# A change to a kernel

A Trainium2 kernel in Tile. Each change is traced through the code before it is run; then its result is given, and at the end why.

## The inputs

From the reference program:

~~~python
D_MODEL = 1024
BATCH = 1
SEQ = 1024
DEPTH = 1
HEAD_DIM = 64
ATTN_WIDTH = D_MODEL // 2
N_ATTN_HEADS = ATTN_WIDTH // HEAD_DIM
N_KV_HEADS = 2
GQA_GROUP = N_ATTN_HEADS // N_KV_HEADS
KV_WIDTH = N_KV_HEADS * HEAD_DIM
N_BRANCH = 3
MLP_WIDTH = D_MODEL - ATTN_WIDTH
MLP_GROUP_DIM = 64
N_MLP_GROUPS = MLP_WIDTH // MLP_GROUP_DIM
MIX_WIDTH = ATTN_WIDTH + MLP_WIDTH
IN_SIZES = (ATTN_WIDTH, KV_WIDTH, KV_WIDTH, KV_WIDTH, KV_WIDTH, KV_WIDTH, KV_WIDTH,
            N_BRANCH * N_ATTN_HEADS, MLP_WIDTH, MLP_WIDTH)
IN_WIDTH = sum(IN_SIZES)
CMP_LEN = 32
CMP_STRIDE = 16
CMP_HIDDEN = 256
SLC_LEN = 64
SLC_TOPK = 16
WINDOW = 512
QBLK = 64
CHUNK = 128
D_FF = -(-8 * D_MODEL // (3 * 256)) * 256
ALPHA = (2.0 * DEPTH) ** 0.25
BETA = (8.0 * DEPTH) ** -0.25
LN_EPS = 1e-5
NEG = -1e30
FORCED_SCORE = 1e6
kernel_name = "hymba_nsa_gmlp_deepnorm_adaln"
_first_inputs = setup_inputs
_narrow_inputs = setup_inputs
~~~

The reference program's inputs, by name, type and shape:

~~~text
x: float32 [1, 1024, 1024]
c: float32 [1, 1024]
w_ada: float32 [1, 1024, 6144]
b_ada: float32 [1, 6144]
w_in: float32 [1, 1024, 2328]
cmp_pos: float32 [1, 2, 32, 64]
cmp_w1: float32 [1, 2, 2048, 256]
cmp_w2: float32 [1, 2, 256, 64]
vn_g: float32 [1, 512]
vn_b: float32 [1, 512]
w_s: float32 [1, 8, 128, 128]
b_s: float32 [1, 8, 128]
out_g: float32 [1, 1024]
w_o: float32 [1, 1024, 1024]
ln1_g: float32 [1, 1024]
ln1_b: float32 [1, 1024]
w1: float32 [1, 1024, 2816]
w3: float32 [1, 1024, 2816]
w2: float32 [1, 2816, 1024]
ln2_g: float32 [1, 1024]
ln2_b: float32 [1, 1024]
~~~

## The kernel

This version passes the check below.

~~~python
from contextlib import ExitStack
import concourse.bass as bass
import concourse.tile as tile
from concourse import mybir
from concourse.masks import make_identity
from concourse._compat import with_exitstack
F32 = mybir.dt.float32
F32R = mybir.dt.float32r
AF = mybir.ActivationFunctionType
ALU = mybir.AluOpType
AX = mybir.AxisListType.X
PSUM = bass.MemoryType.PSUM
MULT, ADD, SUB = ALU.mult, ALU.add, ALU.subtract
S = 1024
D = 1024
NT = 8
NK = 8
NH = 8
FF = 2816
NF = FF // 128
ALPHA = 2.0 ** 0.25
EPS = 1e-5
BIG = 4.0e32
SLOPE = [2.0 ** -(h + 1) for h in range(NH)]
OFF = {"q": 0, "kc": 512, "vc": 640, "ksl": 768, "vsl": 896, "kwn": 1024, "vwn": 1152, "gt": 1280, "u": 1304, "v": 1816}
NOSYNC = mybir.DependencyInfo(mybir.DependencyClass.NoSync, mybir.DependencyReason.DATA)
NB, NR = 41, 4
PMAX, LEAD, TL = 10, 60.0, 2
WO = {(1, 0): 4}
PEVERY, NPT = 1000, 6
GR = ((0, 1), (1, 1), (2, 1), (3, 1), (4, 2), (6, 2))
W1, W2, NBEF, LATE = range(2), range(2, 4), (0, 1, 2), 0
EO, ES = 6, 1
UA, BG, PK, EW = 5, 0, (2, 2, 2, 2, 2, 2, 2, 2), "V"
def f(ap):
    return ap.bitcast(F32)
@with_exitstack
def hymba_kernel(ctx, tc, x, c, w_ada, b_ada, w_in, cmp_pos, cmp_w1, cmp_w2, vn_g, vn_b, w_s, b_s,
                 out_g, w_o, ln1_g, ln1_b, w1, w3, w2, ln2_g, ln2_b, out, dbg=None):
    nc = tc.nc
    x, out = x[0], out[0]
    w_ada, w_in, w_o, w1, w3, w2 = w_ada[0], w_in[0], w_o[0], w1[0], w3[0], w2[0]
    V_, P_, A_ = nc.vector, nc.gpsimd, nc.scalar
    dma = nc.sync.dma_start
    cst = ctx.enter_context(tc.tile_pool(name="cst", bufs=1))
    blk = ctx.enter_context(tc.tile_pool(name="blk", bufs=1))
    sml = ctx.enter_context(tc.tile_pool(name="sml", bufs=2))
    pss = ctx.enter_context(tc.tile_pool(name="pss", bufs=2, space=PSUM))
    psg = ctx.enter_context(tc.tile_pool(name="psg", bufs=4, space=PSUM))
    cnt, lasth, lastp = [0], [], []
    marks = []
    def nm_(p):
        cnt[0] += 1
        return f"{p}{cnt[0]}"
    def B(nm="b", dt=F32):
        return blk.tile([128, 1024], dt, tag="b", name=nm_(nm), bufs=NB)
    def RAW(nm="raw"):
        return blk.tile([128, 1024], F32, tag="raw", name=nm_(nm), bufs=NR)
    def H2(dt=F32, tag="h2"):
        return sml.tile([128, 512], dt, tag=tag, name=nm_(tag), bufs=NPT if tag == "pt" else 4)
    def G(nm="g"):
        return psg.tile([128, 512], F32, tag="g", name=nm_(nm), bufs=3)
    def S2(nm="s"):
        return pss.tile([128, 2, 512], F32, tag="s", name=nm_(nm))
    def order(a, b):
        tc.add_manual_dep(a.ins, b.ins.name, NOSYNC, reason="order")
        return a
    def load(o, i, la=4):
        d = dma(o, i)
        if len(marks) >= la:
            order(d, marks[-la])
        return d
    def mm3(o, lh, rh, start, stop, after=None):
        a = nc.tensor.matmul(o, lh[0], rh[0], start=start, stop=False)
        if after is not None:
            order(a, after)
        nc.tensor.matmul(o, lh[0], rh[1], start=False, stop=False)
        r = nc.tensor.matmul(o, lh[1], rh[0], start=False, stop=stop)
        if stop:
            marks.append(r)
    def rnd(e, o, i):
        if e == "A":
            A_.activation(o, i, AF.Copy)
        elif e == "P":
            P_.tensor_scalar(o, i, 1.0, 0.0, MULT, ADD)
        else:
            V_.tensor_copy(o, i)
    def sub(o, i, h):
        return V_.tensor_tensor(o, i, f(h), SUB)
    def g64(ap):
        return ap.rearrange("p (g d) -> p g d", d=64)
    def bc64(ap, n):
        return ap.unsqueeze(2).to_broadcast([128, n, 64])
    ident = cst.tile([128, 128], F32, name="ident")
    make_identity(nc, ident)
    ones = cst.tile([128, 128], F32, name="ones")
    V_.memset(ones, 1.0)
    mhalf = cst.tile([128, 1], F32, name="mhalf")
    V_.memset(mhalf, -0.5)
    def rstd(o, v, n, scale):
        V_.tensor_scalar(o, v, scale, EPS, MULT, ADD)
        lastp[:] = [P_.tensor_tensor(o, o, mhalf.to_broadcast([128, n]), ALU.pow)]
    def trans4(p, src):
        for j in range(4):
            nc.tensor.transpose(out=p[:, j * 128:(j + 1) * 128], in_=src(j), identity=ident)
    seq = [None]
    def dseq(o, i):
        d = dma(o, i)
        if seq[0] is not None:
            order(d, seq[0])
        seq[0] = d
    rows = B("rows")
    dseq(rows[0:8, 0:128], c.rearrange("o (k p) -> (o k) p", p=128))
    pc = G("pc")
    nc.tensor.transpose(out=pc[:, 0:8], in_=rows[0:8, 0:128], identity=ident[0:8, 0:8])
    ccol = cst.tile([128, 8], F32, name="ccol")
    V_.tensor_copy(ccol, pc[:, 0:8])
    cact = cst.tile([128, 8], F32, name="cact")
    A_.activation(cact, ccol, AF.Tanh, scale=0.5)
    V_.scalar_tensor_tensor(cact, cact, 1.0, ccol, ADD, MULT)
    V_.tensor_scalar(cact, cact, 0.5, None, MULT)
    adat, xt = {}, []
    def load_ada(q, n):
        for k4 in range(0, NK, 4 // n):
            t = B("ada")
            tv = t.rearrange("p (k a n) -> p k a n", k=4 // n, a=2)
            for a in range(2):
                dseq(tv[:, :, a, :], w_ada[k4 * 128:(k4 + 4 // n) * 128, a * 1024 + q * 128:a * 1024 + (q + n) * 128]
                     .rearrange("(k p) n -> p k n", p=128))
            for k in range(4 // n):
                adat[q, k4 + k] = t[:, k * 256 * n:(k + 1) * 256 * n]
    def load_x(hf, j):
        xb = B("x")
        dseq(xb.rearrange("p (t n) -> p t n", t=4),
             x[hf * 512:(hf + 1) * 512, j * 256:(j + 1) * 256].rearrange("(t p) n -> p t n", p=128))
        xt.append(xb)
    def split(raw, eh="A", el="V", n=1024):
        h, l = B("wH", F32R)[:, :n], B("wL", F32R)[:, :n]
        rnd(eh, h, raw)
        if el == "P":
            P_.tensor_tensor(l, raw, f(h), SUB)
        else:
            sub(l, raw, h)
        return h, l
    wvr, wkr, wv, wkc = [], [], [], []
    def load_wv(k2):
        wvr.append(B("wvr"))
        dseq(wvr[k2].rearrange("p (k n) -> p k n", k=2),
             w_in[k2 * 256:(k2 + 1) * 256, OFF["v"]:OFF["v"] + 512].rearrange("(k p) n -> p k n", p=128))
    def load_wkc(k2):
        wkr.append(RAW("wkr")[:, 0:512])
        dseq(wkr[k2].rearrange("p (k n) -> p k n", k=2),
             w_in[k2 * 256:(k2 + 1) * 256, OFF["kc"]:OFF["kc"] + 256].rearrange("(k p) n -> p k n", p=128))
    def split_start(q):
        if q % 2 == 0:
            h, l = split(wvr[q // 2], "A", EW)
            for i in range(2):
                wv.append((h[:, i * 512:(i + 1) * 512], l[:, i * 512:(i + 1) * 512]))
            h, l = split(wkr[q // 2], "A", EW, 512)
            for i in range(2):
                wkc.append((h[:, i * 256:(i + 1) * 256], l[:, i * 256:(i + 1) * 256]))
    for q, n in GR:
        load_ada(q, n)
        if q % 2 == 0:
            load_x(0, q // 2)
        if q == 0:
            dseq(rows[0:48, 128:256], b_ada.rearrange("o (k p) -> (o k) p", p=128))
            for i, v in enumerate((ln1_g, ln1_b, out_g)):
                dseq(rows[i * 8:8 + i * 8, 256:384], v.rearrange("o (k p) -> (o k) p", p=128))
            dseq(rows[24:32, 256:384], b_s[0])
            for i in range(2):
                dseq(rows[0:64, 384 + i * 64:448 + i * 64], cmp_pos[0].rearrange("a l d -> (a l) d"))
        if q % 2 == 0:
            load_wv(q // 2)
            load_wkc(q // 2)
    for j in range(4):
        load_x(1, j)
    cols = cst.tile([128, 80], F32, name="cols")
    pc = G("pc")
    nc.tensor.transpose(out=pc[:, 0:48], in_=rows[0:48, 128:256], identity=ident[0:48, 0:48])
    nc.tensor.transpose(out=pc[:, 48:80], in_=rows[0:32, 256:384], identity=ident[0:32, 0:32])
    nc.tensor.transpose(out=pc[:, 80:144], in_=rows[0:64, 384:512], identity=ident[0:64, 0:64])
    posT = cst.tile([128, 64], F32, name="posT")
    V_.tensor_copy(cols, pc[:, 0:80])
    V_.tensor_copy(posT, pc[:, 80:144])
    bcol, l1g, l1b, og, bs = cols[:, 0:48], cols[:, 48:56], cols[:, 56:64], cols[:, 64:72], cols[:, 72:80]
    mod = cst.tile([128, 4, 8], F32, name="mod")
    def ada_fma(acc, w, k, k0=0):
        if k == k0:
            V_.tensor_scalar(acc, w, cact[:, k:k + 1], None, MULT)
        else:
            V_.scalar_tensor_tensor(acc, w, cact[:, k:k + 1], acc, MULT, ADD)
    def ada_cols(acc, m, j0, c0, n):
        r = sml.tile([128, 2, n], F32, name="adr")
        p = [G("pm") for _ in range(n // 2)] or [G("pm")]
        for a in range(2):
            for i in range(n):
                z = a * n + i
                nc.tensor.transpose(out=p[z // 4][:, z % 4 * 128:(z % 4 + 1) * 128], in_=acc[:, a, i * 128:(i + 1) * 128], identity=ident)
        for z, pp in enumerate(p):
            w = min(2 * n, 4)
            V_.tensor_reduce(out=r.rearrange("p a i -> p (a i)")[:, z * 4:z * 4 + w],
                             in_=pp[:, 0:w * 128].rearrange("p (i q) -> p i q", q=128), op=ADD, axis=AX)
        for a in range(2):
            j = j0 + a
            V_.scalar_tensor_tensor(mod[:, m + a, c0:c0 + n], r[:, a, :], float(a), bcol[:, j * 8 + c0:j * 8 + c0 + n], ADD, ADD)
    def affine_split(p, sc, sh, h, l, e="V"):
        t = H2()
        A_.activation(h, p, AF.Identity, scale=sc, bias=sh)
        if e == "V":
            A_.activation(t, p, AF.Identity, scale=sc, bias=sh)
        else:
            V_.tensor_scalar(t, p, sc, sh, MULT, ADD)
        if e == "P":
            lasth[:] = [P_.tensor_tensor(l, t, f(h), SUB)]
        else:
            lasth[:] = [sub(l, t, h)]
    hH = [B("hH", F32R) for _ in range(NK)]
    hL = [B("hL", F32R) for _ in range(NK)]
    def make_t(k, hf):
        p = G("pt")
        trans4(p, lambda j: xt[hf * 4 + k // 2][:, j * 256 + k % 2 * 128:j * 256 + (k % 2 + 1) * 128])
        return p
    def make_h(k, hf, p):
        cs = slice(hf * 512, hf * 512 + 512)
        affine_split(p, mod[:, 1, k:k + 1], mod[:, 0, k:k + 1], hH[k][:, cs], hL[k][:, cs], "P" if hf else "V")
    def OT(nm="ot"):
        return psg.tile([128, 512], F32, tag="ot", name=nm_(nm), bufs=1)
    def start_mm(k, hf, ts=range(4), kc=True):
        for t in ts:
            sl = slice(hf * 512 + t * 128, hf * 512 + (t + 1) * 128)
            mm3(acc4[t // 2][:, t % 2, :], (hH[k][:, sl], hL[k][:, sl]), wv[k], k == 0, k == NK - 1)
        for a in range(2 if kc else 0):
            wk = [w[:, a * 128:(a + 1) * 128] for w in wkc[k]]
            cs = slice(hf * 512, hf * 512 + 512)
            mm3(acck[a], wk, (hH[k][:, cs], hL[k][:, cs]), k == 0, k == NK - 1)
    def split_w_ws(src, views, small=False):
        raw = RAW()
        rv = raw.rearrange("p (k n) -> p k n", k=NK)
        for (s0, n, d0) in views:
            load(rv[:, :, d0:d0 + n], src[:, s0:s0 + n].rearrange("(k p) n -> p k n", p=128))
        if small:
            r = []
            for a in range(2):
                h, l = H2(F32R, "pt"), H2(F32R, "pt")
                rnd("A", h, raw[:, a * 512:(a + 1) * 512])
                sub(l, raw[:, a * 512:(a + 1) * 512], h)
                r += [(h[:, k * 128:(k + 1) * 128], l[:, k * 128:(k + 1) * 128]) for k in range(4)]
            return r
        h, l = split(raw)
        return [(h[:, k * 128:(k + 1) * 128], l[:, k * 128:(k + 1) * 128]) for k in range(NK)]
    def split_w_ts(src, views, n, per, la=4):
        res = []
        for k0 in range(0, NK, per):
            m = min(per, NK - k0)
            raw = RAW()
            for (s0, w, d0) in views:
                load(raw[:, :per * n].rearrange("p (k n) -> p k n", n=n)[:, :m, d0:d0 + w],
                     src[k0 * 128:(k0 + m) * 128, s0:s0 + w].rearrange("(k p) n -> p k n", p=128), la)
            h, l = B("wH", F32R), B("wL", F32R)
            rnd("A", h[:, :m * n], raw[:, :m * n])
            sub(l[:, :m * n], raw[:, :m * n], h[:, :m * n])
            for i in range(m):
                res.append((h[:, i * n:(i + 1) * n], l[:, i * n:(i + 1) * n]))
        return res
    def proj_ts(t, w, o):
        sl = slice(t * 128, (t + 1) * 128)
        for k in range(NK):
            mm3(o, (hH[k][:, sl], hL[k][:, sl]), w[k], k == 0, k == NK - 1)
    def proj_ws(w, hf, o):
        cs = slice(hf * 512, hf * 512 + 512)
        for k in range(NK):
            mm3(o, w[k], (hH[k][:, cs], hL[k][:, cs]), k == 0, k == NK - 1)
    acc4 = [S2("pv0") for i in range(2)]
    acck = [OT("pkc"), G("pvc")]
    prev = []
    for q, n in GR:
        split_start(q)
        aq, ap_ = H2()[:, 0:n * 256], H2()[:, 0:n * 256]
        P_.tensor_scalar(ap_, adat[q, 0], cact[:, 0:1], 0.0, MULT, ADD)
        for k in range(1, PK[q]):
            tp = H2()[:, 0:n * 256]
            P_.tensor_scalar(tp, adat[q, k], cact[:, k:k + 1], 0.0, MULT, ADD)
            P_.tensor_tensor(ap_, ap_, tp, ADD)
        for k in range(PK[q], NK):
            ada_fma(aq, adat[q, k], k, PK[q])
        V_.tensor_tensor(aq, aq, ap_, ADD)
        pt = [make_t(q, 0)]
        w = [(k, r, r == W2) for k in prev for r in (W1, W2)]
        nb = NBEF[len(prev)]
        for k, r, kc in w[:nb]:
            start_mm(k, 0, r, kc)
        ada_cols(aq.rearrange("p (a n) -> p a n", a=2), 0, 0, q, n)
        if n == 2 and not LATE:
            pt.append(make_t(q + 1, 0))
        make_h(q, 0, pt[0])
        m = nb + (len(w) - nb) // 2
        for k, r, kc in w[nb:m]:
            start_mm(k, 0, r, kc)
        if n == 2 and LATE:
            pt.append(make_t(q + 1, 0))
        for k, r, kc in w[m:]:
            start_mm(k, 0, r, kc)
        if n == 2:
            make_h(q + 1, 0, pt[1])
        prev = list(range(q, q + n))
    for k in prev:
        start_mm(k, 0)
    kT = [B("kT") for _ in range(2)]
    vn = [None] * 4
    def v_gelu(t, o):
        if t % 2 == 0:
            vn[t // 2] = B("vn")
        A_.activation(vn[t // 2][:, (t % 2) * 512:(t % 2) * 512 + 512], o, AF.Gelu_apprx_tanh)
    def norm_v(pairs):
        st = [sml.tile([128, 32], F32, name="st") for _ in pairs]
        for i, t2 in enumerate(pairs):
            a = yield
            order(V_.tensor_reduce(out=st[i][:, 0:16], in_=g64(vn[t2]), op=ADD, axis=AX), a)
            V_.tensor_scalar(st[i][:, 0:16], st[i][:, 0:16], 1.0 / 64, None, MULT)
            a = yield
            order(V_.tensor_tensor(g64(vn[t2]), g64(vn[t2]), bc64(st[i][:, 0:16], 16), SUB), a)
        for i, t2 in enumerate(pairs):
            sq = B("sq")
            A_.activation(sq, vn[t2], AF.Square)
            a = yield
            order(V_.tensor_reduce(out=st[i][:, 16:32], in_=g64(sq), op=ADD, axis=AX), a)
            rstd(st[i][:, 16:32], st[i][:, 16:32], 16, 1.0 / 64)
        for i, t2 in enumerate(pairs):
            gv, g2 = vn[t2], vn[t2].rearrange("p (n d) -> p n d", n=2)
            a = yield
            order(V_.tensor_tensor(g64(gv), g64(gv), bc64(st[i][:, 16:32], 16), MULT), a)
            a = yield
            order(V_.tensor_tensor(g2, g2, vng.unsqueeze(1).to_broadcast([128, 2, 512]), MULT), a)
            a = yield
            order(V_.tensor_tensor(g2, g2, vnb.unsqueeze(1).to_broadcast([128, 2, 512]), ADD), a)
    def advance(gen, after, n):
        for _ in range(n):
            try:
                gen.send(after)
            except StopIteration:
                return
    for hf in range(2):
        if hf:
            wu = split_w_ts(w_in, [(OFF["u"], 512, 0)], 512, 2, 5)
            acc4 = [S2("pv0") for i in range(2)]
            acck = [OT("pkc"), G("pvc")]
            pt = make_t(0, 1)
            for k in range(NK):
                make_h(k, 1, pt)
                if k < NK - 1:
                    pt = make_t(k + 1, 1)
                start_mm(k, 1)
        for a in range(2):
            rnd("VA"[a], kT[a][:, hf * 512:hf * 512 + 512], acck[a])
        for t in range(4):
            v_gelu(hf * 4 + t, acc4[t // 2][:, t % 2, :])
        if hf == 0:
            vngb = B("vngb")
            vng, vnb = vngb[:, 0:512], vngb[:, 512:1024]
            dma(vng, vn_g[0:1].to_broadcast([128, 512]))
            dma(vnb, vn_b[0:1].to_broadcast([128, 512]))
    ws_raw = B("ws")
    wsv = ws_raw.rearrange("p (g s) -> p g s", g=8)
    dma(wsv, w_s[0].rearrange("g t s -> t g s"))
    bgs = [[]]
    def bgstep(n=1):
        for _ in range(n):
            for q in bgs:
                if q:
                    q.pop(0)()
    def lazy(nm):
        c_ = []
        def get():
            if not c_:
                c_.append(B(nm))
            return c_[0]
        return get
    def ada_tiles(src, acc, bias=None):
        def one(k):
            t = RAW("ada")
            for a in range(2):
                load(t[:, a * 512:(a + 1) * 512], src(k, a), 3)
            if k == 0 and bias is not None:
                P_.memset(acc(), 0.0)
                load(acc()[0:1], bias, 3)
                V_.scalar_tensor_tensor(acc(), t, cact[:, 0:1], acc(), MULT, ADD)
            else:
                ada_fma(acc(), t, k)
        for k in range(NK):
            bgs[0].append(lambda k=k: one(k))
        for _ in range(3):
            bgs[0].append(lambda: None)
    rowt = {}
    def ada_row(j, nm):
        acc = lazy("acc")
        ada_tiles(lambda k, a: w_ada[k * 128:(k + 1) * 128, j * 1024 + a * 512:j * 1024 + (a + 1) * 512], acc,
                  b_ada[0:1, j * 1024:(j + 1) * 1024])
        def fin():
            o = rowt[nm] = B(nm)
            for hf in range(2):
                p = G("pr")
                nc.tensor.matmul(p, ones, acc()[:, hf * 512:hf * 512 + 512], start=True, stop=True)
                V_.tensor_scalar(o[:, hf * 512:hf * 512 + 512], p, 1.0, None, ADD)
        bgs[0].append(fin)
    ada_row(2, "g1r")
    for hf in range(2):
        acc_ = lazy("acc")
        ada_tiles(lambda k, a, hf=hf: w_ada[k * 128:(k + 1) * 128, (3 + a) * 1024 + hf * 512:(3 + a) * 1024 + (hf + 1) * 512], acc_)
        bgs[0].append(lambda hf=hf, acc_=acc_: ada_cols(acc_().rearrange("p (a n) -> p a n", a=2), 2, 3, hf * 4, 4))
    A2 = cst.tile([128, 8], F32, name="A2")
    B2 = cst.tile([128, 8], F32, name="B2")
    def fin_ab():
        V_.tensor_tensor(A2, l1g, mod[:, 3, :], MULT)
        V_.tensor_tensor(B2, l1b, mod[:, 3, :], MULT)
        V_.tensor_tensor(B2, B2, mod[:, 2, :], ADD)
    bgs[0].append(fin_ab)
    kcH = cst.tile([128, 2, 64], F32R, name="kcH")
    kcL = cst.tile([128, 2, 64], F32R, name="kcL")
    vcm = [cst.tile([128, 128], F32R, name=f"vcm{i}") for i in range(2)]
    cmps = {}
    def cmp_blk(a, q):
        bb = cmps[a, q] = B("blk")
        bv = bb.rearrange("p (l v n) -> p l v n", l=8, v=2)
        V_.memset(bv[:, :, :, 63:64], 0.0)
        for lp in range(2):
            for kv in range(2):
                base = kT[a][kv * 64:kv * 64 + 64, q * 16 + lp:q * 16 + lp + 1]
                iv = bass.AP(tensor=base.tensor, offset=base.offset, ap=[list(base.ap[0]), [2, 8], [16, 63]])
                pv = posT[kv * 64:kv * 64 + 64, a * 32 + q * 16 + lp:a * 32 + q * 16 + lp + 15:2].unsqueeze(2).to_broadcast([64, 8, 63])
                o = bv[lp * 64:lp * 64 + 64, :, kv, 0:63]
                (V_ if kv or lp else P_).tensor_tensor(o, iv, pv, ADD)
    def cmp_mm(a, q, l4):
        if q == 0 and l4 == 0:
            cmps[a] = OT("hid")
        raw = RAW()
        r0 = (q * 8 + l4) * 128
        load(raw.rearrange("p (l n) -> p l n", l=4), cmp_w1[0, a, r0:r0 + 512].rearrange("(l p) n -> p l n", p=128))
        for l in range(4):
            nc.tensor.matmul(cmps[a][:, 0:256], cmps[a, q][:, (l4 + l) * 128:(l4 + l + 1) * 128], raw[:, l * 256:(l + 1) * 256],
                             start=q == 0 and l4 + l == 0, stop=q == 1 and l4 + l == 7)
    def cmp_fin(a):
        cb = B("cb")
        hs, hT = cb[:, 0:256], cb[:, 256:512].rearrange("p (a n) -> p a n", a=2)
        w2a = cb[:, 512:640].rearrange("p (a d) -> p a d", a=2)
        w2d = cb[:, 640:896].rearrange("p (a z d) -> p a z d", a=2, z=2)
        load(w2a, cmp_w2[0, a].rearrange("(i p) d -> p i d", p=128))
        A_.activation(hs, cmps[a][:, 0:256], AF.Gelu_apprx_tanh)
        yield
        p = G("ph")
        for i in range(2):
            nc.tensor.transpose(out=p[:, i * 128:(i + 1) * 128], in_=hs[:, i * 128:(i + 1) * 128], identity=ident)
        V_.tensor_copy(cb[:, 256:512], p[:, 0:256])
        yield
        p = G("pk2")
        if a == 0:
            for i in range(2):
                V_.tensor_copy(w2d[:, :, i, :], w2a)
            for i in range(2):
                nc.tensor.matmul(p[:, 0:128], w2d[:, i].rearrange("p z d -> p (z d)"), hT[:, i, :], start=(i == 0), stop=(i == 1))
            kf = kcH.rearrange("p v n -> p (v n)")
            rnd("A", kf, p[:, 0:128])
            sub(kcL.rearrange("p v n -> p (v n)"), p[:, 0:128], kf)
        else:
            for i in range(2):
                nc.tensor.matmul(p[:, 0:64], hT[:, i, :], w2a[:, i, :], start=(i == 0), stop=(i == 1))
            for kv in range(2):
                src = p[kv * 64:kv * 64 + 64, 0:64]
                for z in range(2):
                    rnd("A", vcm[kv][z * 64:z * 64 + 64, 0:64], src)
                v0 = vcm[kv][kv * 64:kv * 64 + 64]
                for z in range(2):
                    sub(vcm[kv][z * 64:z * 64 + 64, 64:128], src, v0[:, 0:64])
    ym, ymb = [], []
    def proj_u(t):
        if t % 2 == 0:
            yb = B("ym")
            ymb.append(yb)
            ym.extend([yb[:, 0:512], yb[:, 512:1024]])
        o = G("pu")
        proj_ts(t, wu, o)
        A_.activation(ym[t], o, AF.Gelu_apprx_tanh)
    for a in range(2):
        for q in range(2):
            cmp_blk(a, q)
    proj_u(0)
    proj_u(1)
    bgstep(BG)
    P_.affine_select(out=wsv, in_=wsv, pattern=[[0, 8], [-1, 128]], compare_op=ALU.is_ge, fill=0.0, base=0, channel_multiplier=1)
    wsT = B("wsT")
    for a in range(2):
        p = G("pws")
        trans4(p, lambda j: ws_raw[:, (a * 4 + j) * 128:(a * 4 + j + 1) * 128])
        rnd("A", wsT[:, a * 512:a * 512 + 512], p)
    nv = norm_v((0, 1))
    next(nv)
    advance(nv, lasth[0], 12)
    fins = [cmp_fin(a) for a in range(2)]
    for a in range(2):
        for q in range(2):
            for l4 in (0, 4):
                cmp_mm(a, q, l4)
        next(fins[a])
        proj_u(2 + a)
        bgstep(BG)
        next(fins[a])
    proj_u(4)
    bgstep(BG)
    for a in range(2):
        next(fins[a], None)
    def gating(t2):
        vv = vn[t2].rearrange("p (n g d) -> p n g d", n=2, d=64)
        for g in range(0, 8, 4):
            o = G("psv")
            for gg in range(4):
                nc.tensor.matmul(o[:, gg * 128:(gg + 1) * 128], wsT[:, (g + gg) * 128:(g + gg + 1) * 128], vv[:, :, g + gg, :],
                                 start=True, stop=True)
            for gg in range(4):
                yv = ymb[t2].rearrange("p (n g d) -> p n g d", n=2, d=64)[:, :, g + gg, :]
                lasth[:] = [V_.scalar_tensor_tensor(yv, o[:, gg * 128:(gg + 1) * 128].rearrange("p (n d) -> p n d", d=64),
                                        bs[:, g + gg:g + gg + 1], yv, ADD, MULT)]
    wvg = split_w_ts(w_in, [(OFF["vsl"], 128, 0), (OFF["vwn"], 152, 128)], 280, 3)
    for t in range(UA, NT):
        proj_u(t)
        bgstep()
        if t >= 6:
            gating(t - 6)
    def rms(y, n):
        st = sml.tile([128, 16], F32, name="st8")[:, 0:n]
        sq = (H2() if n == 8 else B("sq"))[:, 0:n * 64]
        A_.activation(sq, y, AF.Square)
        V_.tensor_reduce(out=st, in_=g64(sq), op=ADD, axis=AX)
        rstd(st, st, n, 1.0 / 64)
        P_.tensor_tensor(g64(y), g64(y), bc64(st, n), MULT)
    def q_weights(pr):
        return split_w_ws(w_in, [(pr * 64, 64, 0), (pr * 64 + 256, 64, 64)], pr % 2 == 1)
    V = []
    gate = cst.tile([128, 8, 24], F32, name="gate")
    for t in range(NT):
        if t % 2 == 0:
            vb = B("V", F32R)
            V += [vb[:, 0:512], vb[:, 512:1024]]
        if t == 3:
            wks = split_w_ws(w_in, [(OFF["ksl"], 128, 0)])
            wkw = split_w_ws(w_in, [(OFF["kwn"], 128, 0)])
        o = G("pvg")
        proj_ts(t, wvg, o[:, 0:280])
        vv = V[t].rearrange("p (b z d) -> p b z d", b=4, z=2)
        ov = o[:, 0:256].rearrange("p (b d) -> p b d", d=64)
        rnd("A", vv[:, :, 0, :], ov)
        r = sub(vv[:, :, 1, :], ov, vv[:, :, 0, :])
        A_.activation(gate[:, t, :], o[:, 256:280], AF.Tanh, scale=0.5)
        bgstep()
        if t == 0:
            nv = norm_v((2, 3))
            next(nv)
        advance(nv, r, 2)
        if t == 7:
            gating(2)
    gv2 = gate.rearrange("p t g -> p (t g)")
    V_.tensor_scalar(gv2, gv2, 0.5, 0.5, MULT, ADD)
    g0 = gate[:, 0, :].rearrange("p (h b) -> p h b", b=3)[:, :, 0]
    P_.affine_select(out=g0, in_=g0, pattern=[[0, 8]], compare_op=ALU.is_ge, fill=0.0, base=-31, channel_multiplier=1)
    KHb = {(br, hf): B("KH", F32R) for br in range(2) for hf in range(2)}
    KLb = {(br, hf): B("KL", F32R) for br in range(2) for hf in range(2)}
    KH = lambda br, kv, hf: KHb[br, hf][:, kv * 512:(kv + 1) * 512]
    KL = lambda br, kv, hf: KLb[br, hf][:, kv * 512:(kv + 1) * 512]
    for br in range(2):
        if br:
            wq = q_weights(0)
        for hf in range(2):
            o = G("pk")
            proj_ws(wkw if br else wks, hf, o)
            for kv in range(2):
                ps = slice(kv * 64, kv * 64 + 64)
                po = slice(64 - kv * 64, 128 - kv * 64)
                kh = KH(br, kv, hf)
                rnd("A", kh[ps], o[ps])
                sub(KL(br, kv, hf)[ps], o[ps], kh[ps])
                dma(f(kh[po]), f(kh[ps]))
                dma(f(KL(br, kv, hf)[po]), f(KL(br, kv, hf)[ps]))
            bgstep(2)
            if br == 0 and hf == 0:
                gating(3)
            rms(ymb[br * 2 + hf], 16)
    Qb = {(kv, hf, p): B("Q", F32R) for kv in range(2) for hf in range(2) for p in range(2)}
    Q = lambda h, hf: Qb[h // 4, hf, h % 4 // 2][:, (h % 2) * 512:(h % 2) * 512 + 512]
    def q_group(pr, hf):
        o = G("pq")
        proj_ws(wq, hf, o)
        for a in range(2):
            h = pr + 4 * a
            sc = 0.125 / SLOPE[h]
            ps = slice(a * 64, a * 64 + 64)
            po = slice(64 - a * 64, 128 - a * 64)
            qt = Q(h, hf)
            A_.activation(qt[ps], o[ps], AF.Copy, scale=sc)
            V_.scalar_tensor_tensor(qt[po], o[ps], sc, f(qt[ps]), MULT, SUB)
        bgstep(2)
    for pr in range(4):
        wn = q_weights(pr + 1) if pr < 3 else None
        if pr < 3:
            q_group(pr, 0)
        else:
            bgstep(100)
        q_group(pr, 1)
        wq = wn or wq
    distm, dwc = B("distm"), B("dwc")
    distw, distc = dwc[:, 0:640], dwc[:, 640:760]
    order(P_.iota(distm, pattern=[[1, 1024]], base=-896, channel_multiplier=-1, allow_small_or_imprecise_dtypes=True), marks[-2])
    P_.affine_select(out=distm, in_=distm, pattern=[[-1, 1024]], compare_op=ALU.is_ge, fill=-BIG, base=896, channel_multiplier=1)
    P_.affine_select(out=distw, in_=distm[:, 384:1024], pattern=[[1, 640]], compare_op=ALU.is_ge, fill=-BIG, base=-1,
                     channel_multiplier=-1)
    order(P_.iota(distc, pattern=[[16, 120]], base=31 - 896, channel_multiplier=-1, allow_small_or_imprecise_dtypes=True), marks[-2])
    P_.affine_select(out=distc, in_=distc, pattern=[[-16, 120]], compare_op=ALU.is_ge, fill=-BIG, base=896 - 31, channel_multiplier=1)
    def softmax(P, ps, master, slope, nm, den):
        V_.tensor_tensor_reduce(out=P, in0=ps, in1=master, scale=-slope, scalar=3.0e38, op0=ADD, op1=ALU.min, accum_out=nm)
        A_.activation(P, P, AF.Exp, scale=-1.0, bias=nm, accum_out=den)
    ORDER = list(range(NT - 1, -1, -1))
    ATT = ORDER
    units = [(i, kv, br) for i in ATT for kv in range(2) for br in (0, 2, 1)]
    Y = [None] * NT
    ots, stt, PP = {}, {}, {}
    def span(u):
        i, kv, br = u
        if br == 0:
            return 0, 64
        return (0 if br == 1 else max(0, i - 4) * 128), (i + 1) * 128
    def gcol(i, h, br):
        return gate[:, i, h * 3 + br:h * 3 + br + 1]
    def stage_a(u, hh, pre=False):
        i, kv, br = u
        hf = i // 4
        qs = slice((i % 4) * 128, (i % 4) * 128 + 128)
        lo, hi = span(u)
        if hh == 0:
            stt[u] = sml.tile([128, 3, 4], F32, name="ast", bufs=6)
        st = stt[u]
        ps = S2("ps").rearrange("p a n -> p (a n)")
        if br == 0:
            Pc = PP[u, 0] = sml.tile([128, 4, 64], F32, name="Pc", bufs=2)
            for hh in range(4):
                o = ps[:, hh * 256:hh * 256 + 256]
                ql = Q(kv * 4 + hh, hf)[:, qs]
                nc.tensor.matmul(o, ql, kcH[:, kv:kv + 1, :].to_broadcast([128, 4, 64]), start=True, stop=False)
                nc.tensor.matmul(o, ql, kcL[:, kv:kv + 1, :].to_broadcast([128, 4, 64]), start=False, stop=True)
            for hh in range(4):
                softmax(Pc[:, hh, :], ps[:, hh * 256:hh * 256 + 64], distc[:, 56 - 8 * i:120 - 8 * i], SLOPE[kv * 4 + hh],
                        st[:, 0, hh:hh + 1], st[:, 1, hh:hh + 1])
            V_.reciprocal(st[:, 2, :], st[:, 1, :])
            for hh in range(4):
                P_.tensor_scalar(Pc[:, hh, :], Pc[:, hh, :], st[:, 2, hh:hh + 1], gcol(i, kv * 4 + hh, 0), MULT, MULT)
            return
        h = kv * 4 + hh
        W = hi - lo
        cuts = []
        for kf in range(2):
            a, b = max(lo, kf * 512), min(hi, kf * 512 + 512)
            if a >= b:
                continue
            if b - a < 256:
                if a == kf * 512:
                    b = a + 256
                else:
                    a = b - 256
            cuts.append((kf, ps[:, a:b], slice(a - kf * 512, b - kf * 512)))
        for kf, o, ks in cuts:
            nc.tensor.matmul(o, Q(h, hf)[:, qs], KH(br - 1, kv, kf)[:, ks], start=True, stop=False)
        for kf, o, ks in cuts:
            nc.tensor.matmul(o, Q(h, hf)[:, qs], KL(br - 1, kv, kf)[:, ks], start=False, stop=True)
        if i >= 4:
            P = (RAW("P") if pre else B("P"))[:, 0:W]
        else:
            if hh % 2 == 0:
                PP[u, "b"] = B("P")
            P = PP[u, "b"][:, (hh % 2) * 512:(hh % 2) * 512 + W]
        PP[u, hh] = P
        m = distm[:, 1024 - W:1024] if br == 1 else distw[:, 640 - W:640]
        softmax(P, ps[:, lo:hi], m, SLOPE[h], st[:, 0, hh:hh + 1], st[:, 1, hh:hh + 1])
        V_.reciprocal(st[:, 2, hh:hh + 1], st[:, 1, hh:hh + 1])
        P_.tensor_scalar(P, P, st[:, 2, hh:hh + 1], gcol(i, h, br), MULT, MULT)
    nt_ = [0]
    def stage_t(u, j):
        i, kv, br = u
        lo, hi = span(u)
        pt = G("pt")
        ph = H2(F32R, "pt")
        if br == 0:
            for hh in range(4):
                nc.tensor.transpose(out=pt[0:64, hh * 128:(hh + 1) * 128], in_=PP[u, 0][:, hh, :], identity=ident)
            rnd("A", ph[0:64], pt[0:64])
            sub(ph[64:128], pt[0:64], ph[0:64])
            return ph, None
        trans4(pt, lambda hh: PP[u, hh][:, j * 128 - lo:(j + 1) * 128 - lo])
        pl = H2(F32R, "pt")
        nt_[0] += 1
        if nt_[0] % PEVERY == 0:
            t = H2()
            A_.activation(t, pt, AF.Copy)
            rnd("P", ph, t)
            P_.tensor_tensor(pl, t, f(ph), SUB)
        else:
            rnd("A", ph, pt)
            sub(pl, pt, ph)
        return ph, pl
    def stage_v(u, j, hl):
        i, kv, br = u
        if br == 0:
            ots[i, kv] = OT()
            nc.tensor.matmul(ots[i, kv], vcm[kv], hl[0], start=True, stop=False)
            return
        ot = ots[i, kv]
        vs = V[j][:, ((br - 1) * 2 + kv) * 128:((br - 1) * 2 + kv + 1) * 128]
        last = br == 1 and j == i
        nc.tensor.matmul(ot, vs, hl[0], start=False, stop=False)
        r = nc.tensor.matmul(ot, vs, hl[1], start=False, stop=last)
        if last:
            marks.append(r)
            ots[i, kv] = H2()
            A_.activation(ots[i, kv], ot, AF.Copy)
    def stage_e(i, kv):
        po = G("po")
        trans4(po, lambda hh: ots[i, kv][:, hh * 128:(hh + 1) * 128])
        if Y[i] is None:
            yb = B("y")
            Y[i - i % 2], Y[i - i % 2 + 1] = yb[:, 0:512], yb[:, 512:1024]
        V_.tensor_reduce(out=Y[i][:, kv * 256:kv * 256 + 256].rearrange("p (h d) -> p h d", d=64),
                         in_=po.rearrange("p (h z d) -> p h d z", z=2, d=64), op=ADD, axis=AX)
        if kv == 1:
            rms(Y[i], 8)
    asteps, csteps = [], []
    for n, u in enumerate(units):
        lo, hi = span(u)
        w = 2.0 if u[2] == 0 else (hi - lo) / 128.0
        asteps += [(n, u, hh, w) for hh in range(1 if u[2] == 0 else 4)]
        csteps += [(n, u, j) for j in ([0] if u[2] == 0 else range(lo // 128, hi // 128))]
    na, adone, cdone, live = 5, 10.0, 0.0, 4.0
    for an, au, hh, w in asteps[:na]:
        stage_a(au, hh, True)
    q_group(3, 0)
    tq, eq = [], []
    wo = []
    wor = []
    def load_wo():
        k = len(wor)
        wor.append(RAW("wor"))
        load(wor[k], w_o[k * 128:(k + 1) * 128], 3)
    def ln_stats(r):
        st6 = sml.tile([128, 2, 6], F32, name="st6")
        mv = sml.tile([128, 4], F32, name="mv")
        for a in range(2):
            V_.bn_stats(st6[:, a, :], r[:, a * 512:a * 512 + 512])
        V_.bn_aggr(mv[:, 0:2], st6)
        rstd(mv[:, 2:3], mv[:, 1:2], 1, 1.0)
        return mv
    def make_y(t):
        yH, yL = B("yH", F32R), B("yL", F32R)
        for a in range(2):
            p = G("py")
            trans4(p, lambda j: (ym[t] if a else Y[t])[:, j * 128:(j + 1) * 128])
            sl = slice(a * 512, a * 512 + 512)
            rnd("A", yH[:, sl], p)
            sub(yL[:, sl], p, yH[:, sl])
        return yH, yL
    R = Z = [None] * NT
    h2H, h2L = {}, {}
    def make_h2(hf):
        for k in range(NK):
            if k % 2 == 0:
                b1, b2 = B("h2H", F32R), B("h2L", F32R)
            cs = slice((k % 2) * 512, (k % 2) * 512 + 512)
            h2H[hf, k], h2L[hf, k] = b1[:, cs], b2[:, cs]
            p = (OT("pz") if k % 2 else G("pz")) if hf else S2("pz")[:, 0, :]
            trans4(p, lambda j: Z[hf * 4 + j][:, k * 128:(k + 1) * 128])
            affine_split(p, A2[:, k:k + 1], B2[:, k:k + 1], h2H[hf, k], h2L[hf, k], "VW"[k % 2])
            yield
    def residual(hf):
        for r in Z[hf * 4:hf * 4 + 4]:
            order(P_.tensor_tensor(r, r, lag, MULT), lastp[0])
            P_.tensor_tensor(r, r, lab, ADD)
    def advance_h2(n=1):
        for _ in range(n):
            if h2gen:
                next(h2gen[0], None)
    def split_wo(k):
        if k >= len(wor):
            load_wo()
        h, l = B("woH", F32R), B("woL", F32R)
        A_.activation(h, wor[k], AF.Copy, scale=og[:, k:k + 1])
        V_.scalar_tensor_tensor(l, wor[k], og[:, k:k + 1], f(h), MULT, SUB)
        wo.append((h, l))
    h2gen = []
    groups = [(ORDER[0:2], [1] * 8)] + [([t], [8]) for t in ORDER[2:6]] + [(ORDER[6:8], [2, 2, 1, 1, 1, 1])]
    def out_proj(ts, chunks, ys, os_):
        k0 = 0
        for kn in chunks:
            for (yH, yL), o in zip(ys, os_):
                for hf in range(2):
                    cs = slice(hf * 512, hf * 512 + 512)
                    for k in range(k0, k0 + kn):
                        ks = slice(k * 128, k * 128 + 128)
                        mm3(o[:, hf, :], (yH[:, ks], yL[:, ks]), (wo[k][0][:, cs], wo[k][1][:, cs]), k == 0, k == NK - 1)
                    if kn > 1:
                        advance_h2()
            k0 += kn
            yield
    os0, early, first = [], None, None
    def start_wo():
        nonlocal first
        ts = groups[0][0]
        split_wo(0)
        ys = [make_y(ts[0])]
        yield
        ys.append(make_y(ts[1]))
        yield
        os0[:] = [S2("pwo") for t in ts]
        first = out_proj(*groups[0], ys, os0)
        for k in range(1, NK):
            split_wo(k)
            next(first)
            yield
    NC_ = len(csteps)
    for n in range(NC_ + TL):
        if n < NC_:
            un, u, j = csteps[n]
            if u[2] == 0 and (u[0], u[1]) in WO:
                for k in range(WO[u[0], u[1]]):
                    load_wo()
            while na < len(asteps):
                an, au, hh, w = asteps[na]
                if an > un and (live >= PMAX or adone - cdone >= LEAD):
                    break
                stage_a(au, hh)
                adone += w
                live += (au[2] != 0) * (1.0 if au[0] >= 4 else 0.5)
                na += 1
            tq.append((u, j, stage_t(u, j)))
        if n >= TL:
            u, j, hl = tq.pop(0)
            stage_v(u, j, hl)
            cdone += 2.0 if u[2] == 0 else 4.0
            if u[2] and (j + 1) * 128 == span(u)[1]:
                live -= 4.0 if u[0] >= 4 else 2.0
                if u[2] == 1:
                    eq.append((n + 2, u[0], u[1]))
        if n >= NC_ - EO and early is None:
            early = start_wo()
        if early and n >= NC_ - EO and (n - NC_ + EO) % ES == 0:
            next(early, None)
        while eq and (n >= eq[0][0] or n == NC_ + TL - 1):
            _, i, kv = eq.pop(0)
            stage_e(i, kv)
    ada_row(5, "g2r")
    for _ in early:
        pass
    for n_, (ts, chunks) in enumerate(groups):
        for t in ts:
            Z[t] = B("z")
            load(Z[t], x[t * 128:(t + 1) * 128])
        if n_:
            os_ = [S2("pwo") for t in ts]
            first = out_proj(ts, chunks, ynext, os_)
        else:
            os_ = os0
        for _ in first:
            pass
        if n_ < len(groups) - 1:
            ynext = [make_y(t) for t in groups[n_ + 1][0]]
        bgstep(4)
        for t, o in zip(ts, os_):
            z = Z[t]
            for a in range(2):
                hs = slice(a * 512, a * 512 + 512)
                v = H2()
                V_.tensor_tensor(v, o[:, a, :], rowt["g1r"][:, hs], MULT)
                V_.scalar_tensor_tensor(z[:, hs], z[:, hs], ALPHA, v, MULT, ADD)
            mv = ln_stats(z)
            V_.tensor_scalar(z, z, mv[:, 0:1], mv[:, 2:3], SUB, MULT)
        if t == 4:
            h2gen.append(make_h2(1))
    advance_h2(100)
    h2gen[:] = [make_h2(0)]
    def load_up(src, f0):
        ra = []
        for a in range(2):
            raw = RAW()
            ra.append(raw)
            load(raw.rearrange("p (k n) -> p k n", k=4),
                 src[a * 512:(a + 1) * 512, f0 * 128:(f0 + 2) * 128].rearrange("(k p) n -> p k n", p=128))
        return ra
    def split_up(ra, ff):
        h, l = B("wH", F32R), B("wL", F32R)
        for a in range(2):
            iv = ra[a].rearrange("p (k n) -> p k n", k=4)[:, :, ff * 128:(ff + 1) * 128]
            hv = h[:, a * 512:a * 512 + 512].rearrange("p (k n) -> p k n", k=4)
            lv = l[:, a * 512:a * 512 + 512].rearrange("p (k n) -> p k n", k=4)
            rnd("A", hv, iv)
            sub(lv, iv, hv)
        return h, l
    def up(w13, hf, aH, aL):
        cs = slice(hf * 512, hf * 512 + 512)
        o = []
        for w in w13:
            p = OT("pf") if len(H2S) in (1, 2, 3, 4) and len(o) else G("pf")
            for k in range(NK):
                ws = slice(k * 128, k * 128 + 128)
                mm3(p, (w[0][:, ws], w[1][:, ws]), (h2H[hf, k], h2L[hf, k]), k == 0, k == NK - 1)
                if k % 4 == 3 and H2S:
                    advance_h2(H2S.pop(0))
            o.append(p)
        s = H2()
        A_.activation(s, o[0], AF.Silu)
        V_.tensor_tensor(s, s, o[1], MULT)
        rnd("A", aH[:, cs], s)
        sub(aL[:, cs], s, aH[:, cs])
    def finish(z, t):
        (P_ if t == NT - 3 else V_).tensor_tensor(z, z, l2g, MULT)
        P_.tensor_tensor(z, z, l2b, ADD)
        dma(out[t * 128:(t + 1) * 128], z)
    H2S = [0, 0, 1, 1, 1, 1, 2, 2]
    lag = B("lag")
    load(lag, ln1_g[0:1].to_broadcast([128, 1024]))
    P_.tensor_scalar(lag, lag, ALPHA, 0.0, MULT, ADD)
    lab = B("lab")
    load(lab, ln1_b[0:1].to_broadcast([128, 1024]))
    P_.tensor_scalar(lab, lab, ALPHA, 0.0, MULT, ADD)
    residual(1)
    sizes = [2] * 9 + [4]
    f0 = 0
    for g, nf in enumerate(sizes):
        acts, w2s, ws = [], [], []
        for ff in range(nf):
            if ff % 2 == 0:
                r1, r3 = load_up(w1, f0 + ff), load_up(w3, f0 + ff)
            if g or ff == 0:
                ws.append((split_up(r1, ff % 2), split_up(r3, ff % 2)))
                if g == 0:
                    ws.append((split_up(r1, 1), split_up(r3, 1)))
            acts.append((B("aH", F32R), B("aL", F32R)))
            for hf in (1, 0) if g else (1,):
                up(ws[ff], hf, *acts[ff])
        if g == 0:
            advance_h2(100)
            residual(0)
            for ff in range(nf):
                up(ws[ff], 0, *acts[ff])
        for ff in range(nf):
            raw = RAW("w2r")
            r0 = (f0 + ff) * 128
            load(raw, w2[r0:r0 + 128])
            V_.tensor_tensor(raw, raw, rowt["g2r"], MULT)
            w2s.append(split(raw))
        f0 += nf
        fin = g == len(sizes) - 1
        if fin:
            l2g, l2b = B("l2g"), B("l2b")
            load(l2g, ln2_g[0:1].to_broadcast([128, 1024]), 2)
            load(l2b, ln2_b[0:1].to_broadcast([128, 1024]), 2)
        def down(o, t, hf, ff):
            ts_ = slice(t * 128, t * 128 + 128)
            cs = slice(hf * 512, hf * 512 + 512)
            mm3(o[hf], [a[:, ts_] for a in acts[ff]], [w[:, cs] for w in w2s[ff]], ff == 0, ff == nf - 1,
                marks[-1] if fin and t >= 6 and ff == 0 else None)
        pd_ = {}
        for t in range(NT):
            if t % 2 == 0:
                os_ = []
                for tt in (t, t + 1):
                    if t == (NT - 2 if fin else 2):
                        os_.append([G("pd"), OT("pd") if tt % 2 else G("pd")])
                    else:
                        p = pd_[tt] = S2("pd")
                        os_.append([p[:, 0, :], p[:, 1, :]])
                if t == 0:
                    for ff in range(nf):
                        for tt in range(2):
                            for hf in range(2):
                                down(os_[tt], tt, hf, ff)
            o = os_[t % 2]
            if t >= 2:
                for hf in range(2):
                    for ff in range(nf):
                        down(o, t, hf, ff)
            if not fin:
                if t in (2, 3):
                    for a in range(2):
                        hs = slice(a * 512, a * 512 + 512)
                        V_.tensor_tensor(R[t][:, hs], R[t][:, hs], o[a], ADD)
                else:
                    V_.tensor_tensor(R[t], R[t], pd_[t].rearrange("p a n -> p (a n)"), ADD)
                continue
            st6 = sml.tile([128, 2, 6], F32, name="st6")
            mv = sml.tile([128, 4], F32, name="mv")
            hs = [slice(a * 512, a * 512 + 512) for a in range(2)]
            for a in range(2):
                V_.tensor_tensor(R[t][:, hs[a]], R[t][:, hs[a]], o[a], ADD)
                V_.bn_stats(st6[:, a, :], R[t][:, hs[a]])
            V_.bn_aggr(mv[:, 0:2], st6)
            rstd(mv[:, 2:3], mv[:, 1:2], 1, 1.0)
            z = B("zo")
            if t < NT - 2:
                P_.tensor_scalar(mv[:, 3:4], mv[:, 0:1], mv[:, 2:3], -1.0, MULT, MULT)
                A_.activation(z, R[t], AF.Identity, scale=mv[:, 2:3], bias=mv[:, 3:4])
                if t:
                    finish(*late)
                late = (z, t)
                continue
            if t == NT - 2:
                finish(*late)
            for h in hs:
                V_.scalar_tensor_tensor(z[:, h], R[t][:, h], mv[:, 0:1], l2g[:, h], SUB, MULT)
            for h in hs:
                V_.scalar_tensor_tensor(z[:, h], z[:, h], mv[:, 2:3], l2b[:, h], MULT, ADD)
                dma(out[t * 128:(t + 1) * 128, h], z[:, h])
_INS = ["x", "c", "w_ada", "b_ada", "w_in", "cmp_pos", "cmp_w1", "cmp_w2", "vn_g", "vn_b", "w_s", "b_s",
        "out_g", "w_o", "ln1_g", "ln1_b", "w1", "w3", "w2", "ln2_g", "ln2_b"]
def kernel(**inputs):
    import numpy as _np
    import concourse.bacc as _bacc
    from concourse.bass_utils import run_bass_kernel_spmd as _run
    nc = _bacc.Bacc("TRN2", target_bir_lowering=False, num_devices=1)
    arrays, args = {}, []
    for name in _INS:
        a = _np.ascontiguousarray(inputs[name])
        arrays[f"in_{name}"] = a
        args.append(nc.dram_tensor(f"in_{name}", a.shape, mybir.dt.from_np(a.dtype), kind="ExternalInput").ap())
    o = nc.dram_tensor("out_0", (1, S, D), F32, kind="ExternalOutput").ap()
    with tile.TileContext(nc, schedule_with_timeline_sim=True) as tc:
        hymba_kernel(tc, *args, o)
    r = _run(nc, [arrays], core_ids=[0])
    return r.results[0]["out_0"]
~~~

## The check

Each version is built for the chip and then run in the instruction-level simulator with its race detector on. The run must end, and the outputs must be finite and agree with the reference within bounds. A version can fail by a data race, a semaphore race, a deadlock, NaN or inf, wrong values, a read of memory that it has not written, or a refusal by the build. The simulator fills memory that was never written with NaN and refuses most reads of bytes that still belong to an earlier tile. Tile gives a tile its slot at its first write; tiles of one tag take their slots in the order in which the code first writes them, while other ready work may be reordered; a deadlock over slots is found when the kernel is built.

## Change 1, to the kernel above

~~~diff
--- before.py
+++ after.py
@@ -30,7 +30,7 @@
 PEVERY, NPT = 1000, 6
 GR = ((0, 1), (1, 1), (2, 1), (3, 1), (4, 2), (6, 2))
 W1, W2, NBEF, LATE = range(2), range(2, 4), (0, 1, 2), 0
-EO, ES = 6, 1
+EO, ES = 12, 2
 UA, BG, PK, EW = 5, 0, (2, 2, 2, 2, 2, 2, 2, 2), "V"
 def f(ap):
     return ap.bitcast(F32)
~~~

### Trace

1. The diff has one hunk. `EO, ES = 6, 1` becomes `EO, ES = 12, 2`. These constants are read only in the attention loop, at `if n >= NC_ - EO and early is None` and the stepping line below it. They move the steps of `start_wo`, which touches tag "b" (`yH`, `yL`, `woH`, `woL`), tag "g" (`py`), tag "raw" (`wor`) and PSUM tag "s" (`os0`). No shape or operand changes.

2. The step indices come first, written relative to `NC_`. For i=0 each kv has 3 steps, one per branch, so i=0 occupies -6..-1. For i=1 each kv has 1+2+2 = 5 steps:
 - (1,0,0) at -16, (1,0,2) at -15,-14, (1,0,1) at -13,-12
 - (1,1,0) at -11, (1,1,2) at -10,-9, (1,1,1) at -8,-7

 Old stepping: -6, -5, -4 and so on. New stepping: -12, -10, -8, -6, -4, -2, 0.

3. Question: are the inputs of the early work ready at -12? `make_y` is called for tiles 7 and 6, since `groups[0]` uses `ORDER[0:2]`. Their `Y` halves were written by `stage_e` many steps earlier. `WO = {(1, 0): 4}` loads four `wor` tiles at -16, before `split_wo(0)` at -12, and `if k >= len(wor): load_wo()` covers the rest. This closes.

4. Question: when are the two `os0` tiles first written? The first `next` (-12) does `split_wo(0)` and `make_y(7)`. The second (-10) does `make_y(6)`. The third (-8) runs `os0[:] = [S2("pwo") for t in ts]`, `split_wo(1)` and `next(first)`. The first chunk is 1, so the matmuls of k=0 write both `os0` tiles. Pool `pss` has `bufs=2` and tag "s" serves every `S2`, so from -8 both slots belong to `os0`. Their last readers are the `V_.tensor_tensor(v, o[:, a, :], rowt["g1r"][:, hs], MULT)` lines of group 0, after all eight k have been accumulated.

5. Question: does any `stage_a`, which takes `S2("ps")`, still follow -8 in the code? The look-ahead stops at `an > un and (live >= PMAX ...)` with `PMAX` 10. Each head of a non-compressed unit with i<4 adds 0.5, so a unit adds 2.0. It gives 2.0 back when `stage_v` handles its last step, two iterations later. The call to `stage_a` precedes `stage_v` in an iteration, so at iteration n completions reach only index n-3.

6. At n=-8 completions reach -11, so (1,0,1), ending at -12, is done. Unfinished units are (1,1,2), (1,1,1), (0,0,2), (0,0,1), (0,1,2), (0,1,1): six units, 12.0 in total. Issue proceeds until `live` is 10.0, which is five complete units. The next entry is head 0 of (0,1,1); its number exceeds that of (1,1,1), so the loop breaks. Its four heads are not issued. The `LEAD` test could only delay them further.

7. At n=-7 completions reach -10; (1,1,2) ends at -9, so `live` stays 10. At n=-6 completions reach -9, `live` falls to 8.0, and the four heads of (0,1,1) are issued, after `os0` took both slots at -8. For contrast, under the old constants `os0` is first written at -4, when these heads are already issued.

8. Question: can `ps` of (0,1,1) simply wait until `os0` is evacuated? The heads' `softmax` writes `PP[u, "b"] = B("P")`, tag "b", and cannot run before `ps` exists. Still at n=-6, but after this `stage_a`, `next(early)` runs `split_wo(2)`, whose `B("woH")` and `B("woL")` are also tag "b". Tiles of one tag are first written in code order, so `woH` for k=2 follows that `P`.

9. The cycle closes. `ps` of (0,1,1) needs a slot held by `os0`. `os0` is released after the group 0 evacuation, which needs the k=2..7 matmuls in `out_proj`. Those need `wo[2]` onward, whose tiles come after `P` in tag "b". `P` needs `ps`. The group's own `Z[t] = B("z")` tiles also come after that `P`. Reordering other ready work does not break this, because every link is a slot, tag-order or data dependence.

10. Remaining places: seven steps fall within the loop instead of eight, and `for _ in early: pass` drains what remains, so no k is skipped. Values and accumulation flags are unaffected.

11. Weighing: the only fault found is the two-slot "s" pool being seized by `os0` two iterations before the last `stage_a` calls. It follows from fixed Python bookkeeping and does not depend on timing. The forecast is a deadlock over slots, expected when the kernel is built.

Verdict before the run: it deadlocks (chance of passing: 4 in 100).

### Result

The version deadlocked.

~~~text
DeadlockException: Deadlock detected!
Tile ps1024_5426 (needed by I-5427, InstMatmult from kernel.py::668) is waiting for a slot of tag 's' of pool 'pss' (bufs=2); all of that tag's slots are held by pwo1015_5389, pwo1016_5390.
Tile wor1066_5630 (needed by I-5631, InstDMACopy from kernel.py::69) is waiting for a slot of tag 'raw' of pool 'blk' (bufs=4); all of that tag's slots are held by wor1052_5558, wor1059_5589, wor952_5094, wor953_5096.
If the tiles on a line above must be live at the same time, raise bufs= for their tag or give some of them another tag.
  line 1028, in kernel: with tile.TileContext(nc, schedule_with_timeline_sim=True) as tc:
~~~

## Trying a fix

Steps 4 to 9 found this fault. Tiles `pwo1015_5389` and `pwo1016_5390` are `os0`, holding both `pss` slots; `ps1024_5426` is a late `stage_a` score tile. `wor1066_5630` waits downstream, behind the stalled `split_wo` calls. `os0` must follow the last `stage_a`.

~~~diff
--- before.py
+++ after.py
@@ -814,4 +814,6 @@
         ys.append(make_y(ts[1]))
         yield
+        while na < len(asteps):
+            yield
         os0[:] = [S2("pwo") for t in ts]
         first = out_proj(*groups[0], ys, os0)
~~~

`EO, ES = 12, 2` stays. The step at -8 only yields; at -6 `stage_a` has issued its last heads before `next(early)`, so every `ps` precedes `os0` in tag "s". The drain after the loop finishes the remaining weights. The new risk is tag "b": about 28 older tiles and `P` up to 10 beside four `yH`/`yL` and four `woH`/`woL`. With freed tiles this stays under `NB` 41, by a modest margin. Chance of passing: 88 in 100.

The patched version passed the check.

The pass confirms that holding `os0` back until `na` reaches `len(asteps)` removes the slot cycle; a simulator pass settles nothing about the chip. The patch cures the fault. It gives up the `os0` write at -8, while `make_y` stays at -12 and -10; `os0` is now first written at -6, still ahead of the -4 of the unchanged kernel. The forecast's "about 28 older tiles" is wrong: the live tiles other than `P` recount to about 20, so the total is near 38 of `NB` 41. The run gives no slot count.

## Why change 1 failed

The rule is that tiles of one tag are first written in code order, and a slot is freed only after its tile's last use. The check states the first part. Long-lived `os0` may therefore take both `pss` slots only after the last `ps` on which its own release depends. Before the change, `EO, ES = 6, 1` put the first write of `os0` at -4, after the last `stage_a` at -6.

On a chip. The build stops while the instructions are being ordered, so no program exists and nothing reaches a chip.

The trace in hindsight. The forecast was right, by the real cause. Steps 4 to 9 decided it, and they hold on a recount of the step table, the `live` values (10.0 at -8 and -7, 8.0 at -6) and the code order at -6. The message bears out steps 4 and 7: the holders are the two `pwo` tiles, and a later `ps` waits for them. The stalled `raw` tag was not foretold; `wor952_5094` and `wor953_5096`, the weights for k=2 and k=3, still hold slots, which fits a `split_wo(2)` stalled behind `P` in tag "b", the link in steps 8 and 9. The patched version keeps `EO, ES = 12, 2` and passes once `os0` follows the last `stage_a`. No second fault showed.

To carry over. When a change moves the first write of long-lived accumulators earlier, list the later tiles of the same PSUM tag still to be issued under the look-ahead limits, and check whether the accumulators' release depends, through code order in another tag, on those tiles.
